# A change to a kernel

A Trainium2 kernel in Tile for eight cores. Each change is traced through the code before it is run; then its result is given, and at the end why.

## The inputs

From the reference program:

~~~python
D_MODEL = 1024
BATCH = 1
SEQ = 512
DEPTH = 2
N_HEADS = 4
HEAD_DIM = D_MODEL // N_HEADS
BLOCK = 128
D_FF = 2816
N_EXPERTS = 8
TOP_K = 2
D_FF_EXPERT = D_FF // 4
PLE_DIM = 256
N_A = DEPTH // 2
N_B = DEPTH - N_A
N_DENSE = (DEPTH + 1) // 2
N_MOE = DEPTH // 2
DEEPNORM_ALPHA = (2.0 * DEPTH) ** 0.25
DEEPNORM_BETA = (8.0 * DEPTH) ** -0.25
FORGET_BIAS_INIT = 2.0
LN_EPS = 1e-5
kernel_name = "yoco_stickbreak_fox_moe_deepnorm"
_drawn_inputs = setup_float32
def setup_float32(seed: int = 0) -> dict:
    key = jax.random.key(0)
    ks = jax.random.split(key, 20)
    d = D_MODEL
    f32 = jnp.float32
    sd = d ** -0.5
    beta = DEEPNORM_BETA
    nrm = lambda k, shape: jax.random.normal(k, shape, f32)
    x = nrm(ks[0], (BATCH, SEQ, d))
    p = nrm(ks[1], (DEPTH, BATCH, SEQ, PLE_DIM))
    qkv_col_scale = jnp.concatenate([jnp.ones((2 * d,), f32), jnp.full((d,), beta, f32)])
    a_w_qkv = nrm(ks[2], (N_A, d, 3 * d)) * sd * qkv_col_scale
    a_w_o = nrm(ks[3], (N_A, d, d)) * sd * beta
    kvf_col_scale = jnp.concatenate([jnp.ones((d,), f32), jnp.full((d,), beta, f32),
                                     jnp.ones((N_HEADS,), f32)])
    kvf_w = nrm(ks[4], (d, 2 * d + N_HEADS)) * sd * kvf_col_scale
    kvf_b_f = FORGET_BIAS_INIT + 0.1 * nrm(ks[5], (N_HEADS,))
    b_w_q = nrm(ks[6], (N_B, d, d)) * sd
    b_w_o = nrm(ks[7], (N_B, d, d)) * sd * beta
    ffn_w_gu = nrm(ks[8], (N_DENSE, d, 2 * D_FF)) * sd
    ffn_w_down = nrm(ks[9], (N_DENSE, D_FF, d)) * (D_FF ** -0.5) * beta
    moe_w_router = nrm(ks[10], (N_MOE, d, N_EXPERTS)) * sd
    moe_w_gu = nrm(ks[11], (N_MOE, N_EXPERTS, d, 2 * D_FF_EXPERT)) * sd
    moe_w_down = nrm(ks[12], (N_MOE, N_EXPERTS, D_FF_EXPERT, d)) * (D_FF_EXPERT ** -0.5) * beta
    ple_w_proj = nrm(ks[13], (DEPTH, PLE_DIM, d)) * (PLE_DIM ** -0.5) * beta
    ple_w_gate = nrm(ks[14], (DEPTH, d, d)) * sd
    ln_g = 1.0 + 0.02 * nrm(ks[15], (DEPTH, 2, d))
    ln_b = 0.02 * nrm(ks[16], (DEPTH, 2, d))
    return {"x": x, "p": p, "a_w_qkv": a_w_qkv, "a_w_o": a_w_o,
            "kvf_w": kvf_w, "kvf_b_f": kvf_b_f, "b_w_q": b_w_q, "b_w_o": b_w_o,
            "ffn_w_gu": ffn_w_gu, "ffn_w_down": ffn_w_down,
            "moe_w_router": moe_w_router, "moe_w_gu": moe_w_gu, "moe_w_down": moe_w_down,
            "ple_w_proj": ple_w_proj, "ple_w_gate": ple_w_gate,
            "ln_g": ln_g, "ln_b": ln_b}
def setup_float32(seed=0):
    import zlib
    import numpy as np
    out = dict(_drawn_inputs(seed))
    spreads = {}
    factors = {'kvf_b_f': 64.0}
    for name, (base, spread) in spreads.items():
        noise = np.random.default_rng([zlib.crc32(name.encode()), seed]).standard_normal(out[name].shape)
        drawn = base * np.exp(spread * noise) if base else spread * noise
        out[name] = jnp.asarray(drawn.astype(out[name].dtype))
    for name, factor in factors.items():
        out[name] = (out[name] * factor).astype(out[name].dtype)
    return out
def setup_inputs():
    return {k: jnp.asarray(v).astype(jnp.bfloat16) for k, v in setup_float32(0).items()}
~~~

## The kernel

This version passes the check below.

~~~python
import numpy as np
import ml_dtypes
import concourse.bass as bass
from concourse import mybir
BF = mybir.dt.bfloat16
F32 = mybir.dt.float32
ACT = mybir.ActivationFunctionType
ALU = mybir.AluOpType
AX = mybir.AxisListType
PSUM = bass.MemoryType.PSUM
G8 = [list(range(8))]
ALPHA = float((2.0 * 2) ** 0.25)
EPS = 1e-5
SCALE = 1.0 / 16.0
NEG = -1.0e30
ALL8 = ("core_a", "core_b", "hbm")
def input_shard_spec():
    return {
        "p": (None, None, ALL8, None),
        "ffn_w_down": (None, ALL8, None),
        "moe_w_gu": (None, ALL8, None, None),
        "moe_w_down": (None, ALL8, None, None),
    }
def _static_consts():
    c = np.zeros((128, 128 * 6 + 64), np.float32)
    i = np.arange(128)
    c[:, 0:128] = np.eye(128)
    c[:, 128:256] = (i[:, None] > i[None, :])
    c[:, 256:384] = 1.0
    c[:, 384:512] = (i[:, None] <= i[None, :])
    c[:, 512:640] = 1.0
    c[:, 640:704] = np.arange(1, 65)[None, :]
    c[:, 704:832] = 1.0 / 1024.0
    return c.astype(ml_dtypes.bfloat16)
def _core_consts():
    out = np.zeros((8, 128, 64 + 256), np.float32)
    for core in range(8):
        p = core % 2
        q = np.arange(64)
        tok = 64 * (q // 32) + 32 * p + q % 32
        out[core, :, 0:64] = (np.arange(128)[:, None] < tok[None, :])
        q = np.arange(128)
        tok = 64 * (q // 32) + 32 * p + q % 32
        out[core, :, 64:320] = np.where(np.arange(256)[None, :] <= tok[:, None], 0.0, NEG)
    return out.reshape(8 * 128, -1).astype(ml_dtypes.bfloat16)
def kernel(tc, ins, outs):
    nc = tc.nc
    out = outs[0]
    x = ins["x"][0]
    V, S, P, T = nc.vector, nc.scalar, nc.gpsimd, nc.tensor
    c_static = nc.inline_tensor(_static_consts(), "c_static")
    c_core = nc.inline_tensor(_core_consts(), "c_core")
    pid_s = nc.sync.partition_id()
    pid_v = nc.vector.partition_id()
    h_s = pid_s // 2
    p_v = pid_v % 2
    ctx = []
    LNEXP = "natural_log_exp_and_others"
    def order(a, b, cls=mybir.DependencyClass.NoSync):
        tc.add_manual_dep(a.ins, b.ins.name, mybir.DependencyInfo(cls, mybir.DependencyReason.DATA), reason="order")
        return a
    def gate_on(dmas, b):
        for d in dmas:
            order(d, b, mybir.DependencyClass.Sync)
    def pool(name, bufs=1, **kw):
        cm = tc.tile_pool(name=name, bufs=bufs, **kw)
        ctx.append(cm)
        return cm.__enter__()
    const = pool("const")
    wts = pool("wts")
    act = pool("act")
    tmp = pool("tmp", bufs=2)
    ex = pool("ex")
    ps = pool("ps", bufs=6, space=PSUM)
    psz = pool("psz", bufs=2, space=PSUM)
    def bank(name="bank", dt=F32):
        n = 512 if dt == F32 else 1024
        return ps.tile([128, n], dt, name=name, tag="bank")
    sc = const.tile([128, 832], BF, name="sc")
    ident_t = const.tile([128, 128], BF, name="ident_t")
    nc.sync.dma_start(out=ident_t[:], in_=c_static[:, 0:128])
    ident = ident_t[:, :]
    tri_tail = sc[:, 128:256]
    ones = sc[:, 256:384]
    ones_avg = sc[:, 704:832]
    x_sb = act.tile([128, 4, 1024], BF, name="x_sb", tag="big8")
    for c in range(4):
        nc.sync.dma_start(out=x_sb[:, c, :], in_=x[c * 128:(c + 1) * 128, :])
    def load(name, shape, src, tag=None):
        t = wts.tile(shape, BF, name=name, tag=tag or name)
        nc.sync.dma_start(out=t[:], in_=src)
        return t
    wqkv = ins["a_w_qkv"][0].rearrange("(k q) n -> q k n", q=128)
    wa = [wts.tile([128, 8, 256], BF, name=f"wa{j}", tag=f"wqkv{j}") for j in range(3)]
    for j in (1, 0, 2):
        nc.sync.dma_start(out=wa[j][:], in_=wqkv[:, :, bass.ds(h_s * 256 + 1024 * j, 256)])
    nc.sync.dma_start(out=sc[:], in_=c_static[:, :])
    cc_t = const.tile([128, 320], BF, name="cc_t")
    nc.sync.dma_start(out=cc_t[:], in_=c_core[bass.ds(pid_s * 128, 128), :])
    maskA = cc_t[:, 0:64]
    maskB = cc_t[:, 64:320]
    lnp = const.tile([64, 128], BF, name="lnp")
    for j, nm in enumerate(("ln_g", "ln_b")):
        nc.sync.dma_start(out=lnp[j * 32:(j + 1) * 32, :], in_=ins[nm].rearrange("i j (k q) -> (i j k) q", q=128))
    p_sb = act.tile([64, 2, 256], BF, name="p_sb")
    nc.sync.dma_start(out=p_sb[:], in_=ins["p"][:, 0].rearrange("l t c -> t l c"))
    def dma(out_, in_):
        return nc.sync.dma_start(out=out_, in_=in_)
    def load8(t, src, n=2):
        v = src.rearrange("(k q) n -> q k n", q=128)
        w = 8 // n
        return [dma(t[:, i * w:(i + 1) * w], v[:, i * w:(i + 1) * w]) for i in range(n)]
    wo_a = wts.tile([128, 8, 1024], BF, name="wo_a", tag="wo")
    load8(wo_a, ins["a_w_o"][0])
    wgu = wts.tile([128, 2, 8, 352], BF, name="wgu")
    gsrc = ins["ffn_w_gu"][0].rearrange("(k q) n -> q k n", q=128)
    for j in range(2):
        dma(wgu[:, j], gsrc[:, :, bass.ds(pid_s * 352 + 2816 * j, 352)])
    wproj = {}
    def load_proj(i):
        wproj[i] = wts.tile([128, 2, 1024], BF, name=f"wproj{i}", tag="wproj")
        return [dma(wproj[i][:], ins["ple_w_proj"][i].rearrange("(k q) n -> q k n", q=128))]
    def exch(name, shape, dt=BF):
        return ex.tile(shape, dt, name=name)
    oA_r = exch("oA_r", [128, 8, 64])
    x1_r = [exch(f"x1_r{h}", [128, 8, 256 + 8 * h]) for h in range(2)]
    yA_r = [exch(f"yA_r{i}", [128, 8, 256]) for i in range(2)]
    x2_r = [exch(f"x2_r{h}", [128, 4, 512]) for h in range(2)]
    oB_r = exch("oB_r", [128, 8, 64])
    allbufs = [oA_r, *x1_r, *yA_r, *x2_r, oB_r]
    ccm = tc.collective(replica_groups=G8, shared_outs=[b[:] for b in allbufs], sems=19)
    cc = ccm.__enter__()
    semi = iter(cc.sems)
    def a2a(dst, src, pat="R p S f -> S p R f"):
        sm = next(semi)
        inc = cc.remote_dma_broadcast_einops(dst[:], src[:], remote_sem=sm, rearrange=pat)
        cc.wait_inc(sm, inc, acquire=[dst[:]])
    def allg(dst, src, pat="R p f -> S p R f"):
        sm = next(semi)
        inc = cc.remote_dma_broadcast_einops(dst[:], src[:], remote_sem=sm, repeat=pat)
        cc.wait_inc(sm, inc, acquire=[dst[:]])
    xT = act.tile([128, 8, 512], BF, name="xT", tag="xT")
    for c in range(4):
        b = bank("tp", BF)
        for k in range(8):
            T.transpose(b[:, k * 128:(k + 1) * 128], x_sb[:, c, k * 128:(k + 1) * 128], ident)
        V.tensor_copy(xT[:, 0:4, c * 128:(c + 1) * 128], b[:, 0:512].rearrange("q (k t) -> q k t", t=128))
        S.copy(xT[:, 4:8, c * 128:(c + 1) * 128], b[:, 512:1024].rearrange("q (k t) -> q k t", t=128))
    pid_t = nc.tensor.partition_id()
    p_t = pid_t % 2
    def own_q(xk):
        return xk.rearrange("q (m s) -> q m s", s=64)[:, :, bass.ds(p_t * 32, 32)]
    def ple_proj(l):
        b = bank("proj")
        for m in range(8):
            for k in range(2):
                T.matmul(b[:, m * 64:(m + 1) * 64], lhsT=wproj[l][:, k, m * 128:(m + 1) * 128], rhs=pT[:, l, k, :],
                         start=(k == 0), stop=(k == 1))
        t = act.tile([128, 512], F32, name=f"proj{l}")
        V.tensor_copy(t[:], b[:])
        return t
    OFF = [0, 256, 448, 576, 640]
    def proj_T(wt, rhs_of_k, n, dst, nm):
        for m in range(2):
            b = bank(nm)
            for k in range(8):
                T.matmul(b[:, 0:n], lhsT=wt[:, k, m * 128:(m + 1) * 128], rhs=rhs_of_k(k), start=(k == 0), stop=(k == 7))
            (V.tensor_copy if m == 0 else S.copy)(dst[:, m, :], b[:, 0:n])
    kT = act.tile([128, 2, 512], BF, name="kT", tag="kT")
    proj_T(wa[1], lambda k: xT[:, k, :], 512, kT, "kTp")
    qT = act.tile([128, 2, 256], BF, name="qT", tag="qT")
    proj_T(wa[0], lambda k: own_q(xT[:, k, :]), 256, qT, "qTp")
    spf = act.tile([128, 640], F32, name="spf")
    spb = act.tile([128, 640], BF, name="spb")
    ls = act.tile([128, 640], F32, name="ls")
    zb = [bank("z0"), bank("z1")]
    zslot = [zb[0][:, 0:256], zb[0][:, 256:448], zb[1][:, 0:128], zb[1][:, 128:192]]
    for kb in range(4):
        for m in range(2):
            T.matmul(zslot[kb], lhsT=kT[:, m, kb * 128:(kb + 1) * 128], rhs=qT[:, m, kb * 64:256], start=(m == 0), stop=(m == 1))
    S.preload_act_table(ACT.Softplus)
    for b, lo, hi in ((zb[0], 0, 448), (zb[1], 448, 640)):
        n = hi - lo
        last = S.activation(spf[:, lo:hi], b[:, 0:n], ACT.Softplus, scale=SCALE)
        V.scalar_tensor_tensor(ls[:, lo:hi], b[:, 0:n], SCALE, spf[:, lo:hi], op0=ALU.mult, op1=ALU.subtract)
        P.tensor_copy(spb[:, lo:hi], spf[:, lo:hi])
    order(S.preload_act_table_set(LNEXP), last)
    for kb in range(4):
        V.tensor_tensor(spb[:, OFF[kb]:OFF[kb] + 64], spf[:, OFF[kb]:OFF[kb] + 64], maskA, op=ALU.mult)
    v_sb = act.tile([128, 4, 256], BF, name="v_sb", tag="v_sb")
    for c in range(4):
        b = bank("vp")
        for k in range(8):
            T.matmul(b[:, 0:256], lhsT=xT[:, k, c * 128:(c + 1) * 128], rhs=wa[2][:, k, :], start=(k == 0), stop=(k == 7))
        (V.tensor_copy if c % 2 == 0 else S.copy)(v_sb[:, c, :], b[:, 0:256])
    tb = [bank("t0"), bank("t1")]
    tslot = [tb[0][:, 0:256], tb[0][:, 256:448], tb[1][:, 0:128], tb[1][:, 128:192]]
    for kb in range(4):
        T.matmul(tslot[kb], lhsT=tri_tail, rhs=spb[:, OFF[kb]:OFF[kb + 1]], start=True, stop=(kb == 3))
        for j in range(kb + 1, 4):
            n = 256 - 64 * j
            T.matmul(tslot[kb][:, (j - kb) * 64:(j - kb) * 64 + n], lhsT=ones, rhs=spb[:, OFF[j]:OFF[j + 1]],
                     start=False, stop=(j == 3))
    aT = act.tile([128, 640], BF, name="aT")
    for b, lo, hi in ((tb[0], 0, 448), (tb[1], 448, 640)):
        V.tensor_tensor(ls[:, lo:hi], ls[:, lo:hi], b[:, 0:hi - lo], op=ALU.subtract)
        S.activation(aT[:, lo:hi], ls[:, lo:hi], ACT.Exp)
    for kb in range(4):
        V.tensor_tensor(aT[:, OFF[kb]:OFF[kb] + 64], aT[:, OFF[kb]:OFF[kb] + 64], maskA, op=ALU.mult)
    def attn_out(lhs, rhs_of, dst, nm):
        osend = act.tile([128, 8, 64], BF, name=nm)
        for m in range(2):
            b = bank("o")
            for kb in range(4):
                T.matmul(b[:, kb * 64:256], lhsT=lhs[:, kb, m * 128:(m + 1) * 128], rhs=rhs_of(kb),
                         start=(kb == 0), stop=(kb == 3))
            (V.tensor_copy if m == 0 else S.copy)(osend[:, :, m * 32:(m + 1) * 32],
                                                  b[:, 0:256].rearrange("q (s t) -> q s t", t=32))
        a2a(dst, osend)
    x0 = act.tile([128, 512], F32, name="x0", tag="xf")
    V.tensor_copy(x0[:].rearrange("q (k t) -> q k t", t=64), xT[:, :, bass.ds(pid_v * 64, 64)])
    lng = const.tile([128, 2, 2, 2, 8], F32, name="lng")
    b = bank("tp", BF)
    T.transpose(b[:, 0:64], lnp[:], ident[0:64, 0:64])
    V.tensor_copy(lng[:].rearrange("q a i j k -> q (a i j k)"), b[:, 0:64])
    pT = act.tile([128, 2, 2, 64], BF, name="pT")
    b = bank("tp", BF)
    for l in range(2):
        for k in range(2):
            T.transpose(b[:, (l * 2 + k) * 64:(l * 2 + k + 1) * 64], p_sb[:, l, k * 128:(k + 1) * 128], ident[0:64, 0:64])
    V.tensor_copy(pT[:].rearrange("q l k t -> q (l k t)"), b[:, 0:256])
    attn_out(v_sb, lambda kb: aT[:, OFF[kb]:OFF[kb + 1]], oA_r, "oA_s")
    first_mm = [None]
    def hv(t, h):
        return t[:, h * 256:(h + 1) * 256].rearrange("q (k t) -> q k t", t=64)
    def zbanks(xf, nm):
        hi = act.tile([128, 512], BF, name=nm + "hi", tag="rhi")
        lo = act.tile([128, 512], BF, name=nm + "lo", tag="rlo")
        S.mul(hi[:], xf[:], ALPHA)
        V.scalar_tensor_tensor(lo[:], xf[:], ALPHA, hi[:], op0=ALU.mult, op1=ALU.subtract)
        bs = []
        for h in range(2):
            b = psz.tile([128, 512], F32, name="zz", tag="zz")
            T.matmul(b[:, 0:256], lhsT=ident, rhs=hi[:, h * 256:(h + 1) * 256], start=True, stop=False)
            T.matmul(b[:, 0:256], lhsT=ident, rhs=lo[:, h * 256:(h + 1) * 256], start=False, stop=False)
            bs.append(b)
        return bs
    def wo_mm(bs, wo, src):
        r = src[:].rearrange("q (h p) (m t) -> q h m p t", p=2, m=2)
        for n in range(8):
            for k in range(8):
                i = T.matmul(bs[n // 4][:, (n % 4) * 64:(n % 4 + 1) * 64], lhsT=wo[:, k, n * 128:(n + 1) * 128],
                             rhs=r[:, k // 2, k % 2], start=False, stop=(k == 7 and n % 4 == 3))
                if n == 0 and k == 0:
                    first_mm[0] = i
    def layer_norm(bs, i, j, nm, nxt, after=None):
        eng = (V, P)
        def par(a, h):
            return lng[:, a, i, j, 4 * h:4 * h + 4].unsqueeze(2).to_broadcast([128, 4, 64])
        def bc(t):
            return t.unsqueeze(1).to_broadcast([128, 4, 64])
        zs = act.tile([128, 2, 8, 64], BF, name="zs", tag="zs")
        zg = [act.tile([128, 4, 64], F32, name=f"zg{h}", tag=f"zg{h}") for h in range(2)]
        st = bank("st")
        for h in range(2):
            src = bs[h][:, 0:256].rearrange("q (k t) -> q k t", t=64)
            V.tensor_copy(zs[:, 0, 4 * h:4 * h + 4], src)
            S.activation(zs[:, 1, 4 * h:4 * h + 4], src, ACT.Square)
            V.tensor_tensor(zg[h][:], src, par(0, h), op=ALU.mult)
            for k in range(4 * h, 4 * h + 4):
                i_st = T.matmul(st[:, 0:128], lhsT=ones_avg, rhs=zs[:, :, k], start=(k == 0), stop=(k == 7))
                if k == 0 and after is not None:
                    order(i_st, after)
        mean = tmp.tile([128, 64], F32, name="mean", tag="mean")
        msq = tmp.tile([128, 64], F32, name="msq", tag="msq")
        rs = tmp.tile([128, 64], F32, name="rs", tag="rs")
        mg = [tmp.tile([128, 4, 64], F32, name=f"mg{h}", tag=f"mg{h}") for h in range(2)]
        S.activation(msq[:], st[:, 0:64], ACT.Square)
        V.tensor_copy(mean[:], st[:, 0:64])
        P.tensor_tensor(mg[1][:], bc(mean), par(0, 1), op=ALU.mult)
        V.tensor_tensor(rs[:], st[:, 64:128], msq[:], op=ALU.subtract)
        V.tensor_scalar(rs[:], rs[:], 0.0, EPS, op0=ALU.max, op1=ALU.add)
        S.activation(rs[:], rs[:], ACT.Ln)
        last = S.activation(rs[:], rs[:], ACT.Exp, scale=-0.5)
        order(S.preload_act_table(nxt), last)
        V.tensor_tensor(mg[0][:], bc(mean), par(0, 0), op=ALU.mult)
        xb = []
        for h in range(2):
            eng[h].tensor_tensor(zg[h][:], zg[h][:], mg[h][:], op=ALU.subtract)
            V.tensor_tensor(zg[h][:], zg[h][:], bc(rs), op=ALU.mult)
            t = act.tile([128, 256], BF, name=f"{nm}b{h}", tag=f"xb{h}")
            V.tensor_tensor(t[:].rearrange("q (k t) -> q k t", t=64), zg[h][:], par(1, h), op=ALU.add)
            xb.append(t)
        def full():
            xf = act.tile([128, 512], F32, name=nm + "f", tag="xf")
            for h in range(2):
                P.tensor_tensor(hv(xf, h), zg[h][:], par(1, h), op=ALU.add)
            return xf
        return xb, full
    zA = zbanks(x0, "x0")
    wo_mm(zA, wo_a, oA_r)
    wdn = wts.tile([128, 3, 1024], BF, name="wdn")
    dsrc = ins["ffn_w_down"][0]
    gate_on([*load_proj(0), dma(wdn[:, 0:2], dsrc[0:256].rearrange("(k q) n -> q k n", q=128)),
             dma(wdn[0:96, 2], dsrc[256:352])], first_mm[0])
    x1b, x1full = layer_norm(zA, 0, 0, "x1", ACT.Silu)
    for h in range(2):
        allg(x1_r[h][:, :, 0:256], x1b[h])
    zA = zbanks(x1full(), "x1")
    projA = ple_proj(0)
    def rview(t, k):
        return t[k // 4][:, :, (k % 4) * 64:(k % 4 + 1) * 64]
    def swiglu(gslice, uslice, ff, src, wd, dst, nm):
        nch = (ff + 127) // 128
        hT = act.tile([128, nch, 512], BF, name=nm + "h", tag="xT")
        for c in range(nch):
            w = min(128, ff - c * 128)
            bg, bu = bank("g"), bank("u")
            for k in range(8):
                mm = T.matmul(bg[0:w, :], lhsT=gslice(k, c * 128, w), rhs=rview(src, k), start=(k == 0), stop=(k == 7))
                if c == 0 and k == 0:
                    first_mm[0] = mm
            for k in range(8):
                T.matmul(bu[0:w, :], lhsT=uslice(k, c * 128, w), rhs=rview(src, k), start=(k == 0), stop=(k == 7))
            sg = tmp.tile([128, 512], BF, name="sg", tag="sg")
            last = S.activation(sg[0:w], bg[0:w, :], ACT.Silu)
            V.tensor_tensor(hT[0:w, c], bu[0:w, :], sg[0:w], op=ALU.mult)
        order(S.preload_act_table_set(LNEXP), last)
        for half in range(2):
            ys = tmp.tile([128, 8, 256], BF, name="ys", tag="ys")
            for m4 in range(4):
                m = half * 4 + m4
                b = bank("y")
                for c in range(nch):
                    w = min(128, ff - c * 128)
                    T.matmul(b[:, :], lhsT=wd[0:w, c, m * 128:(m + 1) * 128], rhs=hT[0:w, c], start=(c == 0), stop=(c == nch - 1))
                (V.tensor_copy if m % 2 == 0 else S.copy)(ys[:, :, m4 * 64:(m4 + 1) * 64],
                                                          b[:, :].rearrange("q (s t) -> q s t", t=64))
            a2a(dst[half], ys)
    first_rs, last_rs = [None], [None]
    def rsum(bs, src):
        for h in range(2):
            for r in range(8):
                i = T.matmul(bs[h][:, 0:256], lhsT=ident, rhs=src[h][:, r, :], start=False, stop=(r == 7))
                if h == 0 and r == 0:
                    first_rs[0] = i
        last_rs[0] = i
    swiglu(lambda k, c, w: wgu[:, 0, k, c:c + w], lambda k, c, w: wgu[:, 1, k, c:c + w], 352, x1_r, wdn, yA_r, "fA")
    kvs = ins["kvf_w"].rearrange("(k q) n -> q k n", q=128)
    wb = wts.tile([128, 8, 256], BF, name="wbk", tag="wqkv1")
    wbv = wts.tile([128, 8, 257], BF, name="wbv", tag="wqkv2")
    wbq = wts.tile([128, 8, 256], BF, name="wbq", tag="wqkv0")
    bf_bc = const.tile([128, 1], BF, name="bf_bc")
    wrt = const.tile([128, 8, 8], BF, name="wrt")
    wpg_a = wts.tile([128, 8, 1024], BF, name="wpg_a", tag="wpg")
    wmgu = wts.tile([128, 8, 1408], BF, name="wmgu")
    wmsrc = ins["moe_w_gu"][0, 0].rearrange("(k q) n -> q k n", q=128)
    with nc.allow_non_contiguous_dma(reason="forget column"):
        gate_on([*load8(wpg_a, ins["ple_w_gate"][0]),
                 dma(wbv[:, :, 0:256], kvs[:, :, bass.ds(h_s * 256 + 1024, 256)]),
                 dma(wbv[:, :, 256:257], kvs[:, :, bass.ds(h_s + 2048, 1)]),
                 dma(wb[:], kvs[:, :, bass.ds(h_s * 256, 256)]),
                 dma(wbq[:], ins["b_w_q"][0].rearrange("(k q) n -> q k n", q=128)[:, :, bass.ds(h_s * 256, 256)]),
                 dma(bf_bc[:], ins["kvf_b_f"][None, bass.ds(h_s, 1)].to_broadcast([128, 1])),
                 dma(wrt[:], ins["moe_w_router"][0].rearrange("(k q) n -> q k n", q=128))], first_mm[0])
    rsum(zA, yA_r)
    gate_on([dma(wmgu[:, 2 * i:2 * i + 2], wmsrc[:, 2 * i:2 * i + 2]) for i in range(4)], first_rs[0])
    y1b, y1full = layer_norm(zA, 0, 1, "y1", ACT.Sigmoid, after=last_rs[0])
    def ple(wg, yb, yfull, proj, nm, after):
        yf = yfull()
        xf = act.tile([128, 512], F32, name=nm + "f", tag="plef")
        for h in range(2):
            b = bank("pg")
            for n in range(4 * h, 4 * h + 4):
                for k in range(8):
                    T.matmul(b[:, (n % 4) * 64:(n % 4 + 1) * 64], lhsT=wg[:, k, n * 128:(n + 1) * 128],
                             rhs=yb[k // 4][:, (k % 4) * 64:(k % 4 + 1) * 64], start=(k == 0), stop=(k == 7))
            cs = slice(h * 256, (h + 1) * 256)
            sg = tmp.tile([128, 256], F32, name="psg", tag="psg")
            last = S.activation(sg[:], b[:, 0:256], ACT.Sigmoid)
            if h == 1:
                order(S.preload_act_table_set(LNEXP), last)
            V.tensor_tensor(sg[:], sg[:], proj[:, cs], op=ALU.mult)
            ob = act.tile([128, 256], BF, name=f"{nm}b{h}", tag=f"plb{h}")
            V.tensor_tensor(ob[:], sg[:], yf[:, cs], op=ALU.add)
            after(h, ob)
            P.tensor_tensor(xf[:, cs], sg[:], yf[:, cs], op=ALU.add)
        return xf
    x2f = ple(wpg_a, y1b, y1full, projA, "x2",
              lambda h, ob: allg(x2_r[h], ob[:].rearrange("q (k t) -> q k t", t=64), "R p k t -> S p k (R t)"))
    zB = zbanks(x2f, "x2")
    def x2k(k):
        return x2_r[k // 4][:, k % 4, :]
    v2 = act.tile([128, 4, 256], BF, name="v2", tag="v_sb")
    ft = act.tile([128, 4], F32, name="ft")
    for c in range(4):
        b = bank("vp")
        for k in range(8):
            mm = T.matmul(b[:, 0:257], lhsT=x2k(k)[:, c * 128:(c + 1) * 128], rhs=wbv[:, k, :],
                     start=(k == 0), stop=(k == 7))
            if c == 0 and k == 0:
                first_mm[0] = mm
        if c == 0:
            wo_b = wts.tile([128, 8, 1024], BF, name="wo_b", tag="wo")
            wpg_b = wts.tile([128, 8, 1024], BF, name="wpg_b", tag="wpg")
            wmdn = wts.tile([128, 6, 1024], BF, name="wmdn")
            msrc = ins["moe_w_down"][0, 0]
            gate_on([*load8(wo_b, ins["b_w_o"][0]),
                     dma(wmdn[:, 0:5], msrc[0:640].rearrange("(k q) n -> q k n", q=128)),
                     dma(wmdn[0:64, 5], msrc[640:704]), *load_proj(1),
                     *load8(wpg_b, ins["ple_w_gate"][1])], first_mm[0])
        V.tensor_copy(ft[:, c:c + 1], b[:, 256:257])
        (V.tensor_copy if c % 2 == 0 else S.copy)(v2[:, c, :], b[:, 0:256])
    bff = const.tile([128, 1], F32, name="bff")
    V.tensor_copy(bff[:], bf_bc[:])
    V.tensor_scalar(ft[:], ft[:], bff[:, 0:1], None, op0=ALU.add)
    fa = act.tile([128, 4], F32, name="fa")
    S.activation(fa[:], ft[:], ACT.Abs)
    S.activation(fa[:], fa[:], ACT.Exp, scale=-1.0)
    S.activation(fa[:], fa[:], ACT.Ln, bias=1.0)
    fm = act.tile([128, 4], F32, name="fm")
    V.tensor_scalar(fm[:], ft[:], -1.0, 0.0, op0=ALU.mult, op1=ALU.max)
    V.tensor_tensor(fm[:], fm[:], fa[:], op=ALU.add)
    V.tensor_scalar(fm[:], fm[:], 16.0, None, op0=ALU.mult)
    lhi = act.tile([128, 4], BF, name="lhi")
    lhf = act.tile([128, 4], F32, name="lhf")
    llo = act.tile([128, 4], BF, name="llo")
    V.tensor_copy(lhi[:], fm[:])
    V.tensor_copy(lhf[:], lhi[:])
    V.tensor_tensor(llo[:], fm[:], lhf[:], op=ALU.subtract)
    lbc = act.tile([128, 4, 2, 128], BF, name="lbc", tag="lbc")
    for j, t in enumerate((lhi, llo)):
        V.tensor_copy(lbc[:, :, j, :], t[:].unsqueeze(2).to_broadcast([128, 4, 128]))
    kT2 = act.tile([128, 2, 512], BF, name="kT2", tag="kT")
    proj_T(wb, x2k, 512, kT2, "kTp")
    qT2 = act.tile([128, 2, 256], BF, name="qT2", tag="qT")
    proj_T(wbq, lambda k: own_q(x2k(k)), 256, qT2, "qTp")
    U = const.tile([128, 512], BF, name="U")
    V.tensor_copy(U[:, 0:128], sc[:, 384:512])
    V.memset(U[:, 128:512], 1.0)
    PT = act.tile([128, 640], BF, name="PT")
    for j in range(2):
        n = 256 * (j + 1)
        b = bank("zB")
        for m in range(2):
            T.matmul(b[:, 0:n], lhsT=qT2[:, m, j * 128:(j + 1) * 128], rhs=kT2[:, m, 0:n], start=(m == 0), stop=False)
        for c in range(2 * (j + 1)):
            for hl in range(2):
                T.matmul(b[:, c * 128:n], lhsT=lbc[:, c, hl, :], rhs=U[:, 0:n - c * 128], start=False, stop=False)
        T.matmul(b[:, n - 256:n], lhsT=ident, rhs=maskB, start=False, stop=True)
        mx = tmp.tile([128, 1], F32, name="mx", tag="mx")
        V.tensor_reduce(mx[:], b[:, 0:n], axis=AX.X, op=ALU.max)
        V.tensor_scalar(mx[:], mx[:], -SCALE, None, op0=ALU.mult)
        pe = act.tile([128, 512], F32, name="pe", tag="psg")
        sm = tmp.tile([128, 1], F32, name="sm", tag="sm")
        S.activation(pe[:, 0:n], b[:, 0:n], ACT.Exp, scale=SCALE, bias=mx[:, 0:1], accum_out=sm[:])
        V.reciprocal(sm[:], sm[:])
        pb = tmp.tile([128, 512], BF, name="pb", tag="pb")
        V.tensor_scalar(pb[:, 0:n], pe[:, 0:n], sm[:, 0:1], None, op0=ALU.mult)
        tpb = bank("ptp", BF)
        for kb in range(2 * (j + 1)):
            T.transpose(tpb[:, kb * 128:(kb + 1) * 128], pb[:, kb * 128:(kb + 1) * 128], ident)
        for kb in range(2 * (j + 1)):
            q0 = max(64 * kb, 128 * j)
            w = 128 * (j + 1) - q0
            V.tensor_copy(PT[:, OFF[kb] + q0 - 64 * kb:OFF[kb] + q0 - 64 * kb + w],
                          tpb[:, kb * 128 + q0 - 128 * j:kb * 128 + q0 - 128 * j + w])
    attn_out(v2, lambda kb: PT[:, OFF[kb]:OFF[kb + 1]], oB_r, "oB_s")
    wo_mm(zB, wo_b, oB_r)
    projB = ple_proj(1)
    x3b, x3full = layer_norm(zB, 1, 0, "x3", ACT.Silu)
    x3k = [x3b[k // 4][:, (k % 4) * 64:(k % 4 + 1) * 64] for k in range(8)]
    b = bank("rt")
    for k in range(8):
        T.matmul(b[0:64, 0:8], lhsT=x3k[k], rhs=wrt[:, k, :], start=(k == 0), stop=(k == 7))
    lg = act.tile([64, 8], F32, name="lg")
    V.tensor_copy(lg[:], b[0:64, 0:8])
    x3tok = act.tile([64, 1024], BF, name="x3tok", tag="v_sb")
    bt = bank("xtk", BF)
    for k in range(8):
        T.transpose(bt[0:64, k * 128:(k + 1) * 128], x3k[k], ident)
    S.copy(x3tok[:], bt[0:64, :])
    srt = act.tile([64, 8], F32, name="srt")
    V.max(srt[:], lg[:])
    sel = act.tile([64, 8], BF, name="sel")
    V.tensor_scalar(sel[:], lg[:], srt[:, 1:2], None, op0=ALU.is_ge)
    b = bank("pos")
    T.matmul(b[0:64, 0:8], lhsT=sc[0:64, 384:448], rhs=sel[:], start=True, stop=True)
    T.matmul(b[:, 8:16], lhsT=ones[0:64, :], rhs=sel[:], start=True, stop=True)
    posm = act.tile([64, 8], F32, name="posm")
    V.tensor_tensor(posm[:], b[0:64, 0:8], sel[:], op=ALU.mult)
    slot = act.tile([64, 4, 8, 16], BF, name="slot", tag="kT")
    def slots(c):
        V.tensor_tensor(slot[:, c], sc[0:64, 640 + c * 16:656 + c * 16].unsqueeze(1).to_broadcast([64, 8, 16]),
                        posm[:].unsqueeze(2).to_broadcast([64, 8, 16]), op=ALU.is_equal)
    xsend = [wts.tile([128, 8, 256], BF, name="xs0", tag="wqkv0"), act.tile([128, 8, 264], BF, name="xs1", tag="big8")]
    xd = [x1_r[0][:], x1_r[1][:]]
    def dispatch(h):
        for k2 in range(4):
            b = bank("xd")
            for k in range(2):
                T.matmul(b[:, k * 256:(k + 1) * 256], lhsT=x3tok[:, (k2 * 2 + k) * 128:(k2 * 2 + k + 1) * 128],
                         rhs=slot[:, 2 * h:2 * h + 2].rearrange("t c e s -> t e c s"), start=True, stop=True)
            i = (V.tensor_copy if k2 % 2 == 0 else S.copy)(
                xsend[h][:, :, k2 * 64:(k2 + 1) * 64].rearrange("q e (k s) -> q e k s", s=32),
                b[:, :].rearrange("q (k e s) -> q e k s", k=2, e=8))
            last_d[0] = i
        a2a(xd[h], xsend[h])
    last_d = [None]
    slots(0)
    slots(1)
    dispatch(0)
    V.tensor_copy(xsend[1][:, :, 256:264], b[:, 8:16].unsqueeze(2).to_broadcast([128, 8, 8]))
    slots(2)
    slots(3)
    dispatch(1)
    zB = zbanks(x3full(), "x3")
    num = act.tile([64, 9], F32, name="num")
    V.tensor_scalar(num[:, 0:8], lg[:], srt[:, 0:1], None, op0=ALU.subtract)
    V.tensor_tensor(num[:, 8:9], srt[:, 1:2], srt[:, 0:1], op=ALU.subtract)
    S.activation(num[:], num[:], ACT.Exp)
    den = act.tile([64, 1], F32, name="den")
    V.tensor_scalar(den[:], num[:, 8:9], 1.0, None, op0=ALU.add)
    V.reciprocal(den[:], den[:])
    gt = act.tile([64, 8], BF, name="gt")
    V.tensor_scalar(gt[:], num[:, 0:8], den[:, 0:1], None, op0=ALU.mult)
    gslot = act.tile([64, 4, 128], BF, name="gslot", tag="qT")
    V.tensor_tensor(gslot[:].rearrange("t c (e s) -> t c e s", s=16), slot[:],
                    gt[:].unsqueeze(1).unsqueeze(3).to_broadcast([64, 4, 8, 16]), op=ALU.mult)
    b = bank("gT", BF)
    for c in range(4):
        T.transpose(b[:, c * 64:(c + 1) * 64], gslot[:, c], ident[0:64, 0:64])
    gT = act.tile([128, 4, 64], BF, name="gT")
    V.tensor_copy(gT[:].rearrange("q c t -> q (c t)"), b[:, 0:256])
    hB = act.tile([128, 2, 6, 256], BF, name="hB", tag="xT")
    yret = [yA_r[i // 2][:].rearrange("q r f -> q (r f)")[:, (i % 2) * 1024:(i % 2) * 1024 + 1024] for i in range(4)]
    ysend = [tmp.tile([128, 2, 1024], BF, name=f"ysend{h}", tag="ys") for h in range(2)]
    def expert_h(h):
        for c in range(6):
            w = min(128, 704 - c * 128)
            bg, bu = bank("g"), bank("u")
            for bb, o in ((bg, 0), (bu, 704)):
                for k in range(8):
                    T.matmul(bb[0:w, 0:256], lhsT=wmgu[:, k, o + c * 128:o + c * 128 + w],
                             rhs=xd[h][:, :, k * 32:(k + 1) * 32].rearrange("q r (c s) -> q c r s", s=16),
                             start=(k == 0), stop=(k == 7))
            sg = tmp.tile([128, 256], BF, name="sg", tag="sg")
            last = S.activation(sg[0:w], bg[0:w, 0:256], ACT.Silu)
            V.tensor_tensor(hB[0:w, h, c], bu[0:w, 0:256], sg[0:w], op=ALU.mult)
        return last
    def expert_y(h, send):
        for c2 in range(2):
            for n in range(2):
                b = bank("y")
                for c in range(6):
                    w = min(128, 704 - c * 128)
                    T.matmul(b[:, :], lhsT=hB[0:w, h, c, c2 * 128:(c2 + 1) * 128], rhs=wmdn[0:w, c, n * 512:(n + 1) * 512],
                             start=(c == 0), stop=(c == 5))
                (V.tensor_copy if n == 0 else S.copy)(ysend[h][:, c2, n * 512:(n + 1) * 512], b[:, :])
            if send:
                a2a(yret[2 * h + c2], ysend[h][:, c2], "R (S s) f -> S (R s) f")
    order(P.memset(ysend[1][:], 0.0), last_d[0])
    mxc = act.tile([1, 1], F32, name="mxc")
    V.tensor_reduce(mxc[:], x1_r[1][0:1, :, 256], axis=AX.X, op=ALU.max)
    flag = act.tile([1, 1], mybir.dt.int32, name="flag")
    V.tensor_copy(flag[:], mxc[:])
    last = expert_h(0)
    ET = mybir.EngineType
    fv = nc.values_load(flag[:], engines=(ET.PE, ET.Activation, ET.DVE), min_val=0, max_val=64)
    with tc.If(fv > 32):
        expert_h(1)
        expert_y(1, False)
    S.preload_act_table_set(LNEXP)
    for c2 in range(2):
        a2a(yret[2 + c2], ysend[1][:, c2], "R (S s) f -> S (R s) f")
    expert_y(0, True)
    for n in range(8):
        for c in (2, 3, 0, 1):
            T.matmul(zB[n // 4][:, (n % 4) * 64:(n % 4 + 1) * 64], lhsT=yret[c][:, n * 128:(n + 1) * 128], rhs=gT[:, c],
                     start=False, stop=(c == 1 and n % 4 == 3))
    y2b, y2full = layer_norm(zB, 1, 1, "y2", ACT.Sigmoid)
    fin_r = [x1_r[0][0:64], x1_r[1][0:64, :, 0:256], x2_r[0][0:64].rearrange("q k (a f) -> q (k a) f", f=256),
             x2_r[1][0:64].rearrange("q k (a f) -> q (k a) f", f=256)]
    def emit(h, ob):
        b = bank("otp", BF)
        for k in range(4):
            T.transpose(b[0:64, k * 128:(k + 1) * 128], ob[:, k * 64:(k + 1) * 64], ident)
        for q in range(2):
            fin = act.tile([64, 256], BF, name=f"fin{h}{q}")
            (V.tensor_copy if q == 0 else S.copy)(fin[:], b[0:64, q * 256:(q + 1) * 256])
            allg(fin_r[2 * h + q], fin)
    ple(wpg_b, y2b, y2full, projB, "fo", emit)
    ccm.__exit__(None, None, None)
    fo = out[0].rearrange("(r t) d -> t r d", t=64)
    for q in range(4):
        nc.sync.dma_start(out=fo[:, :, q * 256:(q + 1) * 256], in_=fin_r[q])
    for cm in reversed(ctx):
        cm.__exit__(None, None, None)
~~~

## The check

Each version is built for the chip and then run in the instruction-level simulator with its race detector on. The run must end, and the outputs must be finite and agree with the reference within bounds. A version can fail by a data race, a semaphore race, a deadlock, NaN or inf, wrong values, a read of memory that it has not written, or a refusal by the build. The simulator fills memory that was never written with NaN and refuses most reads of bytes that still belong to an earlier tile. Tile gives a tile its slot at its first write; tiles of one tag take their slots in the order in which the code first writes them, while other ready work may be reordered; a deadlock over slots is found when the kernel is built. The race detector takes semaphore waits and drains, with what follows from them, as order. Queue order serves between TensorE's matmuls and transposes, except in the row-tile case below; on another engine it does not order a compute instruction's write after an earlier compute instruction's read, whatever the distance. It also counts as data races, when nothing orders them, two engines on one PSUM bank and 32-partition quadrant, reads included; two matmuls from different row tiles of one tiling mode into one bank and quadrant; and two Pool instructions in which different Q7 cores both read or both write the same 16 partitions, the cores being counted from each operand's start partition. A wait on an engine's compute instruction covers its earlier compute instructions. Most reads of SBUF or PSUM bytes last written under another tensor's name are refused, padding included.

## Change 1, to the kernel above

~~~diff
--- before.py
+++ after.py
@@ -112,14 +112,11 @@
         return [dma(t[:, i * w:(i + 1) * w], v[:, i * w:(i + 1) * w]) for i in range(n)]
     wo_a = wts.tile([128, 8, 1024], BF, name="wo_a", tag="wo")
     load8(wo_a, ins["a_w_o"][0])
-    wgu = wts.tile([128, 2, 8, 352], BF, name="wgu")
-    gsrc = ins["ffn_w_gu"][0].rearrange("(k q) n -> q k n", q=128)
-    for j in range(2):
-        dma(wgu[:, j], gsrc[:, :, bass.ds(pid_s * 352 + 2816 * j, 352)])
     wproj = {}
     def load_proj(i):
         wproj[i] = wts.tile([128, 2, 1024], BF, name=f"wproj{i}", tag="wproj")
         return [dma(wproj[i][:], ins["ple_w_proj"][i].rearrange("(k q) n -> q k n", q=128))]
+    load_proj(0)
     def exch(name, shape, dt=BF):
         return ex.tile(shape, dt, name=name)
     oA_r = exch("oA_r", [128, 8, 64])
@@ -157,7 +154,7 @@
                 T.matmul(b[:, m * 64:(m + 1) * 64], lhsT=wproj[l][:, k, m * 128:(m + 1) * 128], rhs=pT[:, l, k, :],
                          start=(k == 0), stop=(k == 1))
         t = act.tile([128, 512], F32, name=f"proj{l}")
-        V.tensor_copy(t[:], b[:])
+        S.copy(t[:], b[:])
         return t
     OFF = [0, 256, 448, 576, 640]
     def proj_T(wt, rhs_of_k, n, dst, nm):
@@ -188,11 +185,13 @@
     for kb in range(4):
         V.tensor_tensor(spb[:, OFF[kb]:OFF[kb] + 64], spf[:, OFF[kb]:OFF[kb] + 64], maskA, op=ALU.mult)
     v_sb = act.tile([128, 4, 256], BF, name="v_sb", tag="v_sb")
-    for c in range(4):
+    def v_chunk(c):
         b = bank("vp")
         for k in range(8):
             T.matmul(b[:, 0:256], lhsT=xT[:, k, c * 128:(c + 1) * 128], rhs=wa[2][:, k, :], start=(k == 0), stop=(k == 7))
         (V.tensor_copy if c % 2 == 0 else S.copy)(v_sb[:, c, :], b[:, 0:256])
+    v_chunk(0)
+    v_chunk(1)
     tb = [bank("t0"), bank("t1")]
     tslot = [tb[0][:, 0:256], tb[0][:, 256:448], tb[1][:, 0:128], tb[1][:, 128:192]]
     for kb in range(4):
@@ -201,6 +200,8 @@
             n = 256 - 64 * j
             T.matmul(tslot[kb][:, (j - kb) * 64:(j - kb) * 64 + n], lhsT=ones, rhs=spb[:, OFF[j]:OFF[j + 1]],
                      start=False, stop=(j == 3))
+    v_chunk(2)
+    v_chunk(3)
     aT = act.tile([128, 640], BF, name="aT")
     for b, lo, hi in ((tb[0], 0, 448), (tb[1], 448, 640)):
         V.tensor_tensor(ls[:, lo:hi], ls[:, lo:hi], b[:, 0:hi - lo], op=ALU.subtract)
@@ -297,17 +298,20 @@
                 P.tensor_tensor(hv(xf, h), zg[h][:], par(1, h), op=ALU.add)
             return xf
         return xb, full
+    projA = ple_proj(0)
     zA = zbanks(x0, "x0")
     wo_mm(zA, wo_a, oA_r)
+    wgu = wts.tile([128, 2, 8, 352], BF, name="wgu")
+    gsrc = ins["ffn_w_gu"][0].rearrange("(k q) n -> q k n", q=128)
     wdn = wts.tile([128, 3, 1024], BF, name="wdn")
     dsrc = ins["ffn_w_down"][0]
-    gate_on([*load_proj(0), dma(wdn[:, 0:2], dsrc[0:256].rearrange("(k q) n -> q k n", q=128)),
+    gate_on([*[dma(wgu[:, j], gsrc[:, :, bass.ds(pid_s * 352 + 2816 * j, 352)]) for j in range(2)],
+             dma(wdn[:, 0:2], dsrc[0:256].rearrange("(k q) n -> q k n", q=128)),
              dma(wdn[0:96, 2], dsrc[256:352])], first_mm[0])
     x1b, x1full = layer_norm(zA, 0, 0, "x1", ACT.Silu)
     for h in range(2):
         allg(x1_r[h][:, :, 0:256], x1b[h])
     zA = zbanks(x1full(), "x1")
-    projA = ple_proj(0)
     def rview(t, k):
         return t[k // 4][:, :, (k % 4) * 64:(k % 4 + 1) * 64]
     def swiglu(gslice, uslice, ff, src, wd, dst, nm):
@@ -366,51 +370,47 @@
     rsum(zA, yA_r)
     gate_on([dma(wmgu[:, 2 * i:2 * i + 2], wmsrc[:, 2 * i:2 * i + 2]) for i in range(4)], first_rs[0])
     y1b, y1full = layer_norm(zA, 0, 1, "y1", ACT.Sigmoid, after=last_rs[0])
-    def ple(wg, yb, yfull, proj, nm, after):
+    def ple(wg, yb, yfull, proj, nm, after, parts=2):
         yf = yfull()
         xf = act.tile([128, 512], F32, name=nm + "f", tag="plef")
-        for h in range(2):
+        w = 8 // parts
+        for h in range(parts):
             b = bank("pg")
-            for n in range(4 * h, 4 * h + 4):
+            for n in range(w):
                 for k in range(8):
-                    T.matmul(b[:, (n % 4) * 64:(n % 4 + 1) * 64], lhsT=wg[:, k, n * 128:(n + 1) * 128],
+                    T.matmul(b[:, n * 64:(n + 1) * 64], lhsT=wg[:, k, (w * h + n) * 128:(w * h + n + 1) * 128],
                              rhs=yb[k // 4][:, (k % 4) * 64:(k % 4 + 1) * 64], start=(k == 0), stop=(k == 7))
-            cs = slice(h * 256, (h + 1) * 256)
-            sg = tmp.tile([128, 256], F32, name="psg", tag="psg")
-            last = S.activation(sg[:], b[:, 0:256], ACT.Sigmoid)
-            if h == 1:
-                order(S.preload_act_table_set(LNEXP), last)
+            cs = slice(h * w * 64, (h + 1) * w * 64)
+            sg = tmp.tile([128, 64 * w], F32, name="psg", tag="psg")
+            last = S.activation(sg[:], b[:, 0:64 * w], ACT.Sigmoid)
             V.tensor_tensor(sg[:], sg[:], proj[:, cs], op=ALU.mult)
-            ob = act.tile([128, 256], BF, name=f"{nm}b{h}", tag=f"plb{h}")
+            ob = act.tile([128, 64 * w], BF, name=f"{nm}b{h}", tag=f"plb{h}")
             V.tensor_tensor(ob[:], sg[:], yf[:, cs], op=ALU.add)
             after(h, ob)
-            P.tensor_tensor(xf[:, cs], sg[:], yf[:, cs], op=ALU.add)
+            if parts == 2:
+                P.tensor_tensor(xf[:, cs], sg[:], yf[:, cs], op=ALU.add)
+        if parts == 2:
+            order(S.preload_act_table_set(LNEXP), last)
         return xf
     x2f = ple(wpg_a, y1b, y1full, projA, "x2",
               lambda h, ob: allg(x2_r[h], ob[:].rearrange("q (k t) -> q k t", t=64), "R p k t -> S p k (R t)"))
     zB = zbanks(x2f, "x2")
     def x2k(k):
         return x2_r[k // 4][:, k % 4, :]
-    v2 = act.tile([128, 4, 256], BF, name="v2", tag="v_sb")
     ft = act.tile([128, 4], F32, name="ft")
+    b = bank("fp")
     for c in range(4):
-        b = bank("vp")
         for k in range(8):
-            mm = T.matmul(b[:, 0:257], lhsT=x2k(k)[:, c * 128:(c + 1) * 128], rhs=wbv[:, k, :],
-                     start=(k == 0), stop=(k == 7))
-            if c == 0 and k == 0:
-                first_mm[0] = mm
-        if c == 0:
-            wo_b = wts.tile([128, 8, 1024], BF, name="wo_b", tag="wo")
-            wpg_b = wts.tile([128, 8, 1024], BF, name="wpg_b", tag="wpg")
-            wmdn = wts.tile([128, 6, 1024], BF, name="wmdn")
-            msrc = ins["moe_w_down"][0, 0]
-            gate_on([*load8(wo_b, ins["b_w_o"][0]),
-                     dma(wmdn[:, 0:5], msrc[0:640].rearrange("(k q) n -> q k n", q=128)),
-                     dma(wmdn[0:64, 5], msrc[640:704]), *load_proj(1),
-                     *load8(wpg_b, ins["ple_w_gate"][1])], first_mm[0])
-        V.tensor_copy(ft[:, c:c + 1], b[:, 256:257])
-        (V.tensor_copy if c % 2 == 0 else S.copy)(v2[:, c, :], b[:, 0:256])
+            mm = T.matmul(b[:, c:c + 1], lhsT=x2k(k)[:, c * 128:(c + 1) * 128], rhs=wbv[:, k, 256:257],
+                          start=(k == 0), stop=(k == 7))
+    V.tensor_copy(ft[:], b[:, 0:4])
+    wo_b = wts.tile([128, 8, 1024], BF, name="wo_b", tag="wo")
+    wpg_b = wts.tile([128, 8, 1024], BF, name="wpg_b", tag="wpg")
+    wmdn = wts.tile([128, 6, 1024], BF, name="wmdn")
+    msrc = ins["moe_w_down"][0, 0]
+    gate_on([*load_proj(1), *load8(wo_b, ins["b_w_o"][0]),
+             dma(wmdn[:, 0:5], msrc[0:640].rearrange("(k q) n -> q k n", q=128)),
+             dma(wmdn[0:64, 5], msrc[640:704])], mm)
     bff = const.tile([128, 1], F32, name="bff")
     V.tensor_copy(bff[:], bf_bc[:])
     V.tensor_scalar(ft[:], ft[:], bff[:, 0:1], None, op0=ALU.add)
@@ -439,35 +439,48 @@
     V.tensor_copy(U[:, 0:128], sc[:, 384:512])
     V.memset(U[:, 128:512], 1.0)
     PT = act.tile([128, 640], BF, name="PT")
-    for j in range(2):
+    zs_ = {}
+    for j in (1, 0):
         n = 256 * (j + 1)
-        b = bank("zB")
+        b = zs_[j] = bank("zB")
         for m in range(2):
             T.matmul(b[:, 0:n], lhsT=qT2[:, m, j * 128:(j + 1) * 128], rhs=kT2[:, m, 0:n], start=(m == 0), stop=False)
         for c in range(2 * (j + 1)):
             for hl in range(2):
                 T.matmul(b[:, c * 128:n], lhsT=lbc[:, c, hl, :], rhs=U[:, 0:n - c * 128], start=False, stop=False)
         T.matmul(b[:, n - 256:n], lhsT=ident, rhs=maskB, start=False, stop=True)
+    v2 = act.tile([128, 4, 256], BF, name="v2", tag="v_sb")
+    pbs = {}
+    for j in (1, 0):
+        n = 256 * (j + 1)
+        b = zs_[j]
         mx = tmp.tile([128, 1], F32, name="mx", tag="mx")
         V.tensor_reduce(mx[:], b[:, 0:n], axis=AX.X, op=ALU.max)
         V.tensor_scalar(mx[:], mx[:], -SCALE, None, op0=ALU.mult)
-        pe = act.tile([128, 512], F32, name="pe", tag="psg")
+        pe = act.tile([128, 512], F32, name="pe", tag="pe")
         sm = tmp.tile([128, 1], F32, name="sm", tag="sm")
         S.activation(pe[:, 0:n], b[:, 0:n], ACT.Exp, scale=SCALE, bias=mx[:, 0:1], accum_out=sm[:])
         V.reciprocal(sm[:], sm[:])
-        pb = tmp.tile([128, 512], BF, name="pb", tag="pb")
+        pb = pbs[j] = tmp.tile([128, 512], BF, name="pb", tag="pb")
         V.tensor_scalar(pb[:, 0:n], pe[:, 0:n], sm[:, 0:1], None, op0=ALU.mult)
+    for c in range(4):
+        b = bank("vp")
+        for k in range(8):
+            mm = T.matmul(b[:, 0:256], lhsT=x2k(k)[:, c * 128:(c + 1) * 128], rhs=wbv[:, k, 0:256],
+                          start=(k == 0), stop=(k == 7))
+        S.copy(v2[:, c, :], b[:, 0:256])
+    for j in (1, 0):
         tpb = bank("ptp", BF)
         for kb in range(2 * (j + 1)):
-            T.transpose(tpb[:, kb * 128:(kb + 1) * 128], pb[:, kb * 128:(kb + 1) * 128], ident)
+            T.transpose(tpb[:, kb * 128:(kb + 1) * 128], pbs[j][:, kb * 128:(kb + 1) * 128], ident)
         for kb in range(2 * (j + 1)):
             q0 = max(64 * kb, 128 * j)
             w = 128 * (j + 1) - q0
-            V.tensor_copy(PT[:, OFF[kb] + q0 - 64 * kb:OFF[kb] + q0 - 64 * kb + w],
-                          tpb[:, kb * 128 + q0 - 128 * j:kb * 128 + q0 - 128 * j + w])
+            (V.tensor_copy if kb % 2 == 0 else S.copy)(PT[:, OFF[kb] + q0 - 64 * kb:OFF[kb] + q0 - 64 * kb + w],
+                                                       tpb[:, kb * 128 + q0 - 128 * j:kb * 128 + q0 - 128 * j + w])
     attn_out(v2, lambda kb: PT[:, OFF[kb]:OFF[kb + 1]], oB_r, "oB_s")
+    projB = ple_proj(1)
     wo_mm(zB, wo_b, oB_r)
-    projB = ple_proj(1)
     x3b, x3full = layer_norm(zB, 1, 0, "x3", ACT.Silu)
     x3k = [x3b[k // 4][:, (k % 4) * 64:(k % 4 + 1) * 64] for k in range(8)]
     b = bank("rt")
@@ -532,6 +545,7 @@
         T.transpose(b[:, c * 64:(c + 1) * 64], gslot[:, c], ident[0:64, 0:64])
     gT = act.tile([128, 4, 64], BF, name="gT")
     V.tensor_copy(gT[:].rearrange("q c t -> q (c t)"), b[:, 0:256])
+    gate_on(load8(wpg_b, ins["ple_w_gate"][1]), last_d[0])
     hB = act.tile([128, 2, 6, 256], BF, name="hB", tag="xT")
     yret = [yA_r[i // 2][:].rearrange("q r f -> q (r f)")[:, (i % 2) * 1024:(i % 2) * 1024 + 1024] for i in range(4)]
     ysend = [tmp.tile([128, 2, 1024], BF, name=f"ysend{h}", tag="ys") for h in range(2)]
@@ -581,15 +595,14 @@
     y2b, y2full = layer_norm(zB, 1, 1, "y2", ACT.Sigmoid)
     fin_r = [x1_r[0][0:64], x1_r[1][0:64, :, 0:256], x2_r[0][0:64].rearrange("q k (a f) -> q (k a) f", f=256),
              x2_r[1][0:64].rearrange("q k (a f) -> q (k a) f", f=256)]
-    def emit(h, ob):
+    def emit(q, ob):
         b = bank("otp", BF)
-        for k in range(4):
+        for k in range(2):
             T.transpose(b[0:64, k * 128:(k + 1) * 128], ob[:, k * 64:(k + 1) * 64], ident)
-        for q in range(2):
-            fin = act.tile([64, 256], BF, name=f"fin{h}{q}")
-            (V.tensor_copy if q == 0 else S.copy)(fin[:], b[0:64, q * 256:(q + 1) * 256])
-            allg(fin_r[2 * h + q], fin)
-    ple(wpg_b, y2b, y2full, projB, "fo", emit)
+        fin = act.tile([64, 256], BF, name=f"fin{q}")
+        V.tensor_copy(fin[:], b[0:64, 0:256])
+        allg(fin_r[q], fin)
+    ple(wpg_b, y2b, y2full, projB, "fo", emit, parts=4)
     ccm.__exit__(None, None, None)
     fo = out[0].rearrange("(r t) d -> t r d", t=64)
     for q in range(4):
~~~

### Trace

1. The diff, in order.
- `wgu` and its loads leave the front; `load_proj(0)` moves there (tag `wproj`).
- `ple_proj` copies its bank with `S.copy`.
- `v_chunk`: chunks 0 and 1 before the `t0`/`t1` matmuls, 2 and 3 after.
- `projA` moves before `zbanks(x0)`; `wgu` loads become gated on `first_mm[0]`.
- `ple` takes `parts`; tags `psg`, `plb0..3`; the LNEXP preload follows the loop.
- The forget column gets its own bank `fp`; gating moves to its last matmul.
- Attention B is split into loops over `j` in (1, 0); `v2` comes between them; `pe` gets its own tag; PT copies alternate V and S.
- `projB` goes before `wo_mm`; the `wpg_b` load is gated on `last_d[0]`.
- `emit` handles a quarter, with four parts.

2. `wproj`. `load_proj(0)` writes it from the front; `ple_proj(0)` reads it after `pT` is written. `load_proj(1)` reuses the single slot only once the matmuls of `ple_proj(0)` are done, and those come earlier in code. `proj0` is F32 in SBUF, written by ScalarE from PSUM, a legal pair. No cycle.

3. `wgu`. Its first write now waits for the first `wo_mm` matmul, which needs `wo_a` and `oA_r`. Neither needs `wgu`. Its reader, `swiglu`, comes after. The next gated DMAs (`wpg_a` and the rest) wait on `swiglu`'s first matmul, which needs `wgu`, issued before them. Can the DMA queue block itself? Each gate depends only on earlier loads, so it cannot.

4. `v_chunk`. Bank requests run z0, z1, vp, vp, t0, t1, vp, vp over 6 slots. The seventh needs any one of the six free; z0, for one, is released by Softplus and the `ls` op, which depend on neither `t` nor later `vp`. The eighth can take z1, released likewise. Each chunk c writes `v_sb[:, c, :]`, c = 0..3, all before `attn_out`. Closed.

5. `ple` with `parts=2`: w = 4, column (4h+n)·128, `cs` = 256h..256h+256; identical to before. LNEXP is ordered after `last`, the h = 1 sigmoid. With `parts=4`: w = 2; h = 0 uses weight columns 0..255 and `cs` 0:128; h = 2 uses 512..767 and 256:384; h = 3 uses 768..1023 and 384:512. Bank columns 0:128 are written and read. `xf` is neither written nor read there, so it takes no slot. No Exp or Ln follows, so the missing preload costs nothing.

6. `emit(q, ob)`: `ob` is [128,128], two channel blocks of 64 tokens. Transposes write `b[0:64, 0:128]` and `128:256`; `fin` copies 0:256. Block k of part q is channel block 2q+k, so `fin` holds channels 256q..256q+255, which the final DMA puts at `q * 256`. The four `allg` calls match the four before: total a2a/allg 1+2+2+2+1+2+4+4 = 18, under 19 semaphores.

7. Do remote writes into `x2_r` or `x1_r` meet a late local reader? `fin_r[2]` aliases `x2_r[0]`. A peer sends it only after its last layer norm, which needs `yret` from every core. Each core's `yret` follows its dispatch, which follows `attn_out(v2...)`; `v2`, `kT2`, `qT2` and `ft`, the readers of `x2_r`, all feed that attention. Moving the `v2` matmuls later leaves them before `attn_out`. Closed.

8. Forget bank. For c = 0..3, k = 0..7, `b[:, c:c+1]` accumulates; `start` at each c clears the bank's written bits, yet earlier columns are finished and, by the Trainium skill's PSUM page, the data stays. `V.tensor_copy(ft[:], b[:, 0:4])` reads four written columns. `wbv[:, k, 256:257]` was loaded by its own DMA. `mm` at the gate is c = 3, k = 7. Good.

9. Attention B. zB for j = 1 uses 512 columns, for j = 0 uses 256; both banks live while `vp` cycles through the other four. `U` and `lbc` are written before. The two `pb` tiles fit `tmp` with 2 buffers; `mx` and `sm` too. `pe` has one slot: the j = 0 exp waits for the j = 1 scaling, with no reverse dependence. `ptp` takes a slot after the `vp` copies or z releases; none waits on `ptp`.

10. PT copies: V takes even kb, S odd kb, from one bank `tpb`. Do both engines meet on a bank? The accesses are to one tensor, and Tile serialises same-bank pairs of two engines, so the collision the PSUM page warns of is ordered. Coverage: j = 1 gives kb 0 columns 128:256, kb 1 320:448, kb 2 448:576, kb 3 576:640; j = 0 gives 0:128 and 256:320. All 640 are written.

11. `v2` shares tag `v_sb`: order v_sb, v2, x3tok by first write is kept. `wpg_b` first writes after `last_d[0]`, the last `S.copy` of dispatch(1); `wpg_a`'s readers are long finished; the reader is the final `ple`. The If block does not touch it.

12. Space, per partition. Growth: `plb2` and `plb3`, 256 B each, 512 B; `pe` takes the 2048 B that act's `psg` had. Sum: const 4288, wts 101408, act 58112, tmp 20096, ex 26752: 210656 B against about 208 KiB. It fits with about 2,100 B left.

13. `projB` before `wo_mm`: the `proj` bank needs one ps slot, `wproj1` is loaded, `pT` is still live. No dependence on `oB_r`, so nothing circular.

14. Weighing: no step leaves a fault. The riskiest access is the V/S split of `tpb`, closed by Tile's same-bank serialisation; next is the space total, closed by the byte sum. The forecast is that the version passes.

Verdict before the run: it passes the check (chance of passing: 87 in 100).

### Result

The version passed the check.

## Why change 1 passed

A near version read memory that it had not written, or went out of bounds:

~~~text
concourse.bass_interp.WorkerFailure: Worker process crashed during simulation: 1 (exit code 1), 2 (exit code 1), 3 (exit code 1), 4 (exit code 1), 5 (exit code 1), 6 (exit code 1), 7 (exit code 1), 8 (exit code 1)
Worker 1 raised RuntimeError: Attempt to read data for sbuf tensor wdn_457 (id: 41) accessed memory that's uninitialized
(The other workers' errors are in this exception's `raised`, and on stderr.)
~~~

From that version to this one:

~~~diff
--- before.py
+++ after.py
@@ -304,7 +304,9 @@
     wgu = wts.tile([128, 2, 8, 352], BF, name="wgu")
     gsrc = ins["ffn_w_gu"][0].rearrange("(k q) n -> q k n", q=128)
-    gate_on([dma(wgu[:, j], gsrc[:, :, bass.ds(pid_s * 352 + 2816 * j, 352)]) for j in range(2)], first_mm[0])
     wdn = wts.tile([128, 3, 1024], BF, name="wdn")
     dsrc = ins["ffn_w_down"][0]
+    gate_on([*[dma(wgu[:, j], gsrc[:, :, bass.ds(pid_s * 352 + 2816 * j, 352)]) for j in range(2)],
+             dma(wdn[:, 0:2], dsrc[0:256].rearrange("(k q) n -> q k n", q=128)),
+             dma(wdn[0:96, 2], dsrc[256:352])], first_mm[0])
     x1b, x1full = layer_norm(zA, 0, 0, "x1", ACT.Silu)
     for h in range(2):
@@ -359,7 +361,5 @@
     wmsrc = ins["moe_w_gu"][0, 0].rearrange("(k q) n -> q k n", q=128)
     with nc.allow_non_contiguous_dma(reason="forget column"):
-        gate_on([dma(wdn[:, 0:2], dsrc[0:256].rearrange("(k q) n -> q k n", q=128)),
-                 dma(wdn[0:96, 2], dsrc[256:352]),
-                 *load8(wpg_a, ins["ple_w_gate"][0]),
+        gate_on([*load8(wpg_a, ins["ple_w_gate"][0]),
                  dma(wbv[:, :, 0:256], kvs[:, :, bass.ds(h_s * 256 + 1024, 256)]),
                  dma(wbv[:, :, 256:257], kvs[:, :, bass.ds(h_s + 2048, 1)]),
~~~

The break most easily made here is the place of the `wdn` loads. Change 1 rebuilds the `gate_on` list that holds them: `load_proj(0)` leaves it and the `wgu` loads enter it. The two `wdn` DMAs stay there, ahead of `layer_norm(zA, 0, 0, "x1", ACT.Silu)` and so ahead of the `swiglu(... wdn, yA_r, "fA")` call. That call reads `wd[0:w, c, m * 128:(m + 1) * 128]`, for c = 0, 1 with 128 rows and c = 2 with 96, and the DMAs write exactly `wdn[:, 0:2]` and `wdn[0:96, 2]`.

The near version traced the same two DMAs in the later list with `wpg_a`, after the `swiglu` call. In code order the read then has no earlier write, so the later DMA cannot be its source. Worker 1 raised that sbuf tensor `wdn_457` "accessed memory that's uninitialized". The message does not name the reading instruction; the only read of `wdn` in the code is the `T.matmul` with `lhsT=wd[...]` in `swiglu`.

The deciding rule comes from the code and the message: for most reads, this `T.matmul`'s among them, a tile must be written, in the order traced, before its first reader. The gate on `first_mm[0]`, the first `wo_mm` matmul, only delays the load. The passing run shows nothing about the chip.

The trace in hindsight. The forecast was right. The recounts agree: 18 transfers under `sems=19`, PT covered over all 640 columns, 210656 B of about 208 KiB, leaving about 2,100 B. Step 3 came nearest to the real risk, closing the order of load, gate and reader for `wgu`, but no step checks `wdn`, which shares its `gate_on` list and which the near version broke. Step 7 asked about `x2_r` or `x1_r` and argued only `x2_r`; the passing run reports no race on `x1_r`. Step 10 rested on Tile serialising the V and S reads of `tpb`, and the run raised no bank conflict.

To carry over. When weight loads are regrouped under a later gate, check for every tile in the list, not just the moved one, that its DMA is still traced before the first call that reads it.
